# A change to a kernel

A Trainium2 kernel in Tile. Each change is traced through the code before it is run; then its result is given, and at the end why.

## The inputs

From the reference program:

~~~python
D_MODEL = 2048
BATCH = 1
SEQ = 256
DEPTH = 2
D_MIX = D_MODEL
DIFF_WIDTH = D_MIX // 2
DIFF_HEAD_DIM = 128
DIFF_V_DIM = 2 * DIFF_HEAD_DIM
DIFF_HEADS = DIFF_WIDTH // DIFF_V_DIM
MLA_V = 128
MLA_HEADS = (D_MIX - DIFF_WIDTH) // MLA_V
MLA_NOPE = 128
MLA_ROPE = 64
Q_LORA = D_MODEL // 4
KV_LORA = D_MODEL // 8
D_FF = 4 * D_MODEL
NUM_BUCKETS = 32
MAX_DISTANCE = 128
ROPE_THETA = 10000.0
Q_BLOCK = 128
EPS = 1e-6
DIFF_Q_COLS = DIFF_HEADS * 2 * DIFF_HEAD_DIM
DIFF_K_COLS = DIFF_HEADS * 2 * DIFF_HEAD_DIM
DIFF_V_COLS = DIFF_HEADS * DIFF_V_DIM
OFF_DQ = 0
OFF_DK = OFF_DQ + DIFF_Q_COLS
OFF_DV = OFF_DK + DIFF_K_COLS
OFF_CQ = OFF_DV + DIFF_V_COLS
OFF_CKV = OFF_CQ + Q_LORA
OFF_KR = OFF_CKV + KV_LORA
IN_COLS = OFF_KR + MLA_ROPE
kernel_name = "hybrid_diffattn_mla_encoder"
_drawn_inputs = setup_inputs
def setup_inputs(seed: int = 0) -> dict:
    key = jax.random.key(seed)
    ks = jax.random.split(key, 24)
    f32 = jnp.float32
    def nrm(k, shape, scale):
        return jax.random.normal(k, shape, f32) * scale
    x = jax.random.normal(ks[0], (BATCH, SEQ, D_MODEL), f32)
    c = jax.random.normal(ks[1], (BATCH, D_MODEL), f32)
    offset = jax.random.randint(ks[2], (BATCH,), 0, 1024, dtype=jnp.int32)
    positions = (offset[:, None] + jnp.arange(SEQ, dtype=jnp.int32)[None, :]).astype(jnp.int32)
    return {
        "x": x,
        "c": c,
        "positions": positions,
        "rel_bias_table": nrm(ks[3], (NUM_BUCKETS, DIFF_HEADS), 0.5),
        "w_ada": nrm(ks[4], (DEPTH, D_MODEL, 6 * D_MODEL), D_MODEL ** -0.5),
        "b_ada": nrm(ks[5], (DEPTH, 6 * D_MODEL), 0.02),
        "w_in": nrm(ks[6], (DEPTH, D_MODEL, IN_COLS), D_MODEL ** -0.5),
        "diff_lambda_q1": nrm(ks[7], (DEPTH, DIFF_HEAD_DIM), 0.1),
        "diff_lambda_k1": nrm(ks[8], (DEPTH, DIFF_HEAD_DIM), 0.1),
        "diff_lambda_q2": nrm(ks[9], (DEPTH, DIFF_HEAD_DIM), 0.1),
        "diff_lambda_k2": nrm(ks[10], (DEPTH, DIFF_HEAD_DIM), 0.1),
        "diff_subln_g": 1.0 + nrm(ks[11], (DEPTH, DIFF_V_DIM), 0.02),
        "q_norm_g": 1.0 + nrm(ks[12], (DEPTH, Q_LORA), 0.02),
        "w_uq": nrm(ks[13], (DEPTH, Q_LORA, MLA_HEADS * (MLA_NOPE + MLA_ROPE)), Q_LORA ** -0.5),
        "kv_norm_g": 1.0 + nrm(ks[14], (DEPTH, KV_LORA), 0.02),
        "w_ukv": nrm(ks[15], (DEPTH, KV_LORA, MLA_HEADS * (MLA_NOPE + MLA_V)), KV_LORA ** -0.5),
        "w_o": nrm(ks[16], (DEPTH, D_MIX, D_MODEL), D_MIX ** -0.5),
        "w_mlp_in": nrm(ks[17], (DEPTH, D_MODEL, D_FF), D_MODEL ** -0.5),
        "w_mlp_out": nrm(ks[18], (DEPTH, D_FF, D_MODEL), D_FF ** -0.5),
        "final_norm_g": 1.0 + nrm(ks[19], (D_MODEL,), 0.02),
    }
def setup_inputs(seed=0):
    import zlib
    import numpy as np
    out = dict(_drawn_inputs(seed))
    spreads = {}
    factors = {'diff_lambda_k1': 8.0,
     'diff_lambda_q2': 4.538,
     'diff_subln_g': 7.15,
     'q_norm_g': 8.0,
     'kv_norm_g': 8.0,
     'final_norm_g': 2.942}
    for name, (base, spread) in spreads.items():
        noise = np.random.default_rng([zlib.crc32(name.encode()), seed]).standard_normal(out[name].shape)
        drawn = base * np.exp(spread * noise) if base else spread * noise
        out[name] = __import__('jax').numpy.asarray(drawn.astype(out[name].dtype))
    for name, factor in factors.items():
        out[name] = (out[name] * factor).astype(out[name].dtype)
    return out
~~~

## The kernel

This version passes the check below. Parts that the changes do not touch are left out, as marked.

~~~python
import math
from contextlib import ExitStack
import numpy as np
import concourse.bass as bass
from concourse import mybir
from concourse.masks import make_identity
F32 = mybir.dt.float32
F32R = mybir.dt.float32r
I32 = mybir.dt.int32
AF = mybir.ActivationFunctionType
ALU = mybir.AluOpType
AX = mybir.AxisListType
P = 128
T = 256
D = 2048
NK = D // P
# ... lines 17 to 19 left out
DFF = 8192
NFB = DFF // D
EPS = 1e-6
INV_D = 1.0 / D
# ... lines 24 to 49 left out
def two_pi_parts():
    parts, rest = [], 2.0 * math.pi
    for _ in range(6):
        e = math.floor(math.log2(rest))
        q = 2.0 ** (e - 5)
        part = math.floor(rest / q) * q
        parts.append(part)
        rest -= part
    parts.append(rest)
    return parts
def consts():
    c = np.zeros((P, NCONST), np.float32)
    p = np.arange(P)
    c[p, C_DELTA + p % 32] = 1.0
    c[p, C_PERM + (p ^ 32)] = 1.0
    for g in range(8):
        for r in range(4):
            b = 4 * g + r
            n = b % 16
            lo, hi = BUCKET_FROM[n], BUCKET_FROM[n + 1] - 1
            sign = -1.0 if b < 16 else 1.0
            rows = slice(32 * r, 32 * r + 32)
            if b == 16:
                c[rows, C_CB + g], c[rows, C_W2 + g] = 0.0, -1.0
            else:
                c[rows, C_CB + g] = -sign * (lo + hi) / 2.0
                c[rows, C_W2 + g] = ((hi - lo) / 2.0 + 0.25) ** 2
    c[:, C_ONE : C_ONE + 2] = 1.0
    c[:32, C_ONE + 1] = 0.0
    c[:, C_FREQ] = np.asarray(INV_FREQ, np.float32)[p % 32]
    c[:, C_SGN] = np.where(p % 64 < 32, -1.0, 1.0)
# ... lines 81 to 88 stand in the diff
        self.nc, self.tc, self.io = tc.nc, tc, io
        pool = lambda name, bufs, **k: ctx.enter_context(tc.tile_pool(name=name, bufs=bufs, **k))
        self.cp = pool("cp", 1)
        self.wp = pool("wp", 4)
        self.up = pool("up", 40)
        self.tp = pool("tp", 6)
        self.sp = pool("sp", 8)
        self.pp = pool("pp", 8, space=bass.MemoryType.PSUM)
        self.dp = pool("dp", 1, space=bass.MemoryType.DRAM)
        self.ada_todo, self.ada_here, self.rate, self.credit = [], [], 0.0, 0.0
# ... lines 99 to 104 stand in the diff
        return f"{s}_{self.n}"
    def u(self, name, dt=F32):
        return self.up.tile([P, 2, T], dt, tag="u", name=self.name(name))
    def t(self, name, dt=F32):
        return self.tp.tile([P, 2, T], dt, tag="t", name=self.name(name))
    def s(self, name, n=2):
        return self.sp.tile([P, n], F32, tag=f"s{n}", name=self.name(name), bufs=8 if n < P else 1)
    def bank(self, name):
        return self.pp.tile([P, 2, T], F32, tag="b", name=self.name(name))
    def weights(self, src, width=2048, order=None):
        raw = self.raw(src, width)
        half = width // 2
        out = []
        for i in range(2):
            w, ins = self.part(raw, i, half, order and order[1], order and order[0])
            out.append(w)
        self.more_ada(ins)
        return out
    def part(self, raw, i, half, after=None, hi_after=None):
        v = raw[:, i * half : (i + 1) * half]
        hi = self.wp.tile([P, half], F32R, tag="hi", name=self.name("hi"), bufs=4)
        lo = self.wp.tile([P, half], F32R, tag="lo", name=self.name("lo"), bufs=4)
        ins = self.nc.scalar.activation(hi, v, AF.Copy)
        if hi_after is not None:
            self.behind(ins, hi_after)
        ins = self.nc.vector.tensor_tensor(lo, v, hi.bitcast(F32), ALU.subtract)
        if after is not None:
            self.behind(ins, after)
        return (hi, lo), ins
    def more_ada(self, after):
# ... lines 135 to 137 left out
        self.credit += self.rate
# ... lines 139 to 145 left out
    def parts(self, name):
        v = self.u(name, F32R)
        return v[:, 0], v[:, 1], v.rearrange("p a b -> p (a b)")
    def split(self, val, name, wide=False):
# ... lines 150 to 154 left out
        out = [self.parts(name) for _ in range(2)]
        for i, (hi, lo, _) in enumerate(out):
# ... lines 157 to 159 left out
    def mac(self, ps, w, c, m, x, first, last, shared=False, after=None):
        mm = self.nc.tensor.matmul
        hi, lo = w[0][:, c : c + m], w[1][:, c : c + m]
        ins = mm(ps, hi, x[0], start=first, stop=False, skip_group_check=shared)
        if after is not None:
            self.behind(ins, after)
        mm(ps, hi, x[1], start=False, stop=False, skip_group_check=shared)
        self.last_mac = mm(ps, lo, x[0], start=False, stop=last, skip_group_check=shared)
    def tile_cols(self, ps, src, xs, m=P):
        nk = len(xs)
        w = self.weights(src, nk * m)
        per = nk // 2
        for k in range(nk):
            self.mac(ps, w[k // per], (k % per) * m, m, xs[k], k == 0, k == nk - 1)
    def wides(self, srcs, xs):
        mm = self.nc.tensor.matmul
        nk = len(xs)
        per = nk // 2
        tiles = [(self.bank("ps"), self.weights(src, nk * P)) for src in srcs]
        part = lambda w, k, j: w[k // per][j][:, (k % per) * P : (k % per) * P + P]
        for ps, w in tiles:
            for k, x in enumerate(xs):
                mm(ps.rearrange("p a b -> p (a b)"), part(w, k, 0), x[2], start=k == 0, stop=False)
        for ps, w in tiles:
            for k, x in enumerate(xs):
                mm(ps[:, 0], part(w, k, 1), x[0], start=False, stop=k == nk - 1)
        return [ps for ps, _ in tiles]
    def pair(self, srcs, xs):
        ps = self.bank("ps")
        for j, src in enumerate(srcs):
            self.tile_cols(ps[:, j], src, xs)
# ... lines 191 to 193 left out
    def by_k_weights(self, srcs, n, whole, order=None):
        out = []
        for src in srcs:
# ... lines 197 to 201 left out
            else:
                w = self.weights(src, 2 * half, order)
            out.append((w, half))
        return out
    def by_k(self, banks, blocks, xs, k0, nk, n=4, whole=None, apart=False):
        for b, (w, half) in enumerate(blocks):
            for i in range(len(w) * half // (n * P)):
                k = k0 + i
                for j in range(n):
                    tile = n * b + j
                    ps, last = banks[tile // 2][:, tile % 2], k == nk - 1 and tile % 2 == 1
                    c = (i * n + j) * P
                    first = k == 0 and tile % 2 == 0
                    if whole:
                        v = w[c // half][:, c % half : c % half + P]
                        self.nc.tensor.matmul(ps, v, whole[k], start=first, stop=last, skip_group_check=True)
                    else:
                        other = self.last_mac if apart and b and i == 0 else None
                        self.mac(ps, w[c // half], c % half, P, xs[k], first, last, True, other)
    def wide_by_k(self, banks, blocks, xs, k0, nk):
        mm = self.nc.tensor.matmul
        n = len(banks)
        (w, half), = blocks
        groups = [range(n)] if k0 else [range(n // 2), range(n // 2, n)]
        last = None
        for g in groups:
            for i in range(2 * half // (n * P)):
                k = k0 + i
                x, _, both = xs[k]
                part = lambda j, h: w[(i * n + j) * P // half][h][:, (i * n + j) * P % half :][:, :P]
                for h in (1, 0) if k == 0 else (0, 1):
                    for j in g:
                        ps = banks[j]
# ... lines 235 to 239 left out
                        if last is not None:
                            self.behind(ins, last)
            last = ins
    def tokens_by_k(self, pss, w, xs, first, last):
        mm = self.nc.tensor.matmul
        for k, (x, (hi, lo)) in enumerate(zip(xs, w)):
            for t in range(2):
                xh, xl = (v[:, t * P : (t + 1) * P] for v in x[:2])
                ps = pss[t].rearrange("p a b -> p (a b)")
                mm(ps, xh, hi, start=first and k == 0, stop=False)
                mm(ps, xh, lo, start=False, stop=False)
                mm(ps, xl, hi, start=False, stop=last and k == len(xs) - 1)
    def rows_by_k(self, pss, w, xs, kq, ts=(0, 1)):
        mm = self.nc.tensor.matmul
        part = lambda i, h: w[i // 2][h][:, i % 2 * 512 : i % 2 * 512 + 512]
        for h in range(2):
            for i in range(4):
                for t in ts:
                    ps = pss[t].rearrange("p a b -> p (a b)")
                    c = slice(t * P, (t + 1) * P)
                    xh, xl, _ = xs[4 * kq + i]
                    if h == 0:
                        mm(ps, xh[:, c], part(i, 0), start=kq == 0 and i == 0, stop=False)
                        mm(ps, xl[:, c], part(i, 0), start=False, stop=False)
                    else:
                        self.last_mm = mm(ps, xh[:, c], part(i, 1), start=False, stop=kq == 3 and i == 3)
    def rows(self, src, xs, c, last=False):
        pss = [self.bank("pr") for _ in range(2)]
        for kq in range(2 if last else 4):
            if last and kq == 1:
                self.first_squares()
            self.rows_by_k(pss, self.weights(src[c, kq]), xs, kq)
        if last:
            self.quiet = True
            w = [self.weights(src[c, kq]) for kq in (2, 3)]
            for t in range(2):
                for kq in (2, 3):
                    self.rows_by_k(pss, w[kq - 2], xs, kq, (t,))
        return pss
    def small(self, src, xs, n):
        w = self.weights(src)
        nk = len(xs)
        per = nk // 2
        for j in range(n):
            if j % 2 == 0:
                ps = self.bank("pss")
            for k in range(nk):
                self.mac(ps[:, j % 2], w[k // per], (k % per) * n * P + j * P, P, xs[k], k == 0, k == nk - 1)
            if j % 2:
                yield ps
    def copy(self, ps, name, scale=1.0):
        t = self.u(name)
        self.nc.scalar.activation(t, ps, AF.Copy, scale=scale)
        return t
    def ada_plan(self):
        self.mod, self.macc = {}, {}
        for l in range(DEPTH):
            for g in range(6):
                self.mod[l, g] = self.cp.tile([P, NK], F32, name=f"mod{l}{g}")
                self.macc[l, g] = self.cp.tile([P, NK], F32, name=f"macc{l}{g}")
# ... lines 300 to 303 left out
    def ada_load(self):
        w = self.wp.tile([P, D], F32, tag="raw", name=self.name("ada"), bufs=5)
        l, g, i = self.ada_todo.pop(0)
        self.nc.sync.dma_start(w, self.io["w_ada"][l, NK * g + i])
# ... lines 308 to 314 left out
    def ada_sums(self, after=None):
        nc = self.nc
        for w, l, g, i in self.ada_here:
# ... lines 318 to 321 left out
            if after is not None:
                self.behind(ins, after)
            self.sums.append(ins)
            n = 1 if (l, i) in ((0, 0), (0, 1)) and g < 2 else 2
            if i % 2 or n == 1:
                c = slice(i + 1 - n, i + 1)
                v = V_BADA + 96 * l + NK * g + i + 1
# ... lines 329 to 345 left out
    def setup(self):
        nc, io, cp = self.nc, self.io, self.cp
        self.ada_plan()
        self.cond = cp.tile([P, D], F32, name="cond")
        ck = cp.tile([P, NK], F32, name="ck")
# ... lines 351 to 357 left out
        for h in range(2):
            for t in range(2):
                xt[t][h] = self.wp.tile([P, D // 2], F32, tag=("hi", "lo")[h], name=self.name("xt"), bufs=4)
                q = nc.scalar if (h, t) == (1, 0) else nc.sync
                ins = q.dma_start(xt[t][h], io["x"][t, :, D // 2 * h : D // 2 * h + D // 2])
                if q is nc.scalar:
# ... lines 364 to 383 left out
        self.x = cp.tile([P, NK, T], F32, name="x")
        self.xr = self.x.rearrange("p (a b) c -> p a (b c)", a=2)
        tot = self.sp.tile([P, 2, 2], F32, tag="s22", name="xsq")
        for h in range(2):
            for t in range(2):
                junk = self.bias[:, 2 * t : 2 * t + 2].rearrange("p a b c -> p (a b c)")
                ins = nc.scalar.activation(junk, xt[t][h], AF.Square, accum_out=tot[:, h, t : t + 1])
                self.behind(ins, cond_act)
        def turn(n, after=None, later=False):
# ... lines 393 to 399 left out
            def copy(after):
                ins = nc.scalar.activation(self.x[:, k : k + 2], ps, AF.Copy)
                if after is not None:
                    self.behind(ins, after)
            return copy if later else copy(after)
        return tot, turn
# ... lines 406 to 415 left out
        ps = self.bank("pl")[:, 0, :4]
# ... lines 417 to 460 left out
    def bias_rel(self, a, after=None):
# ... lines 462 to 464 left out
        for t in range(2):
# ... lines 466 to 468 left out
            if after is not None:
# ... lines 470 to 492 left out
    def bias_part(self, a):
        nc = self.nc
        lh, ll = self.bt[2:]
        ps = self.bank("pb")
        out = ps.rearrange("p a b -> p (a b)")
        for i, (g, oh) in enumerate(self.marks):
# ... lines 499 to 532 left out
    def sumsq(self, acc, val, alone=False):
# ... lines 534 to 540 left out
        if acc is None:
# ... lines 542 to 548 left out
    def rstd(self, acc, n, warm=False, after=None):
        nc = self.nc
        bank = self.bank("pn")
        ps, r = bank[:, 0, :2], self.s("rms")
        acc = acc[:2] + acc[3:]
        for i, a in enumerate(acc):
# ... lines 555 to 563 left out
        if after is not None:
# ... lines 565 to 568 left out
    def spread(self, out, r, tot, n):
        nc = self.nc
        self.last_sqrt = nc.scalar.activation(r, tot, AF.Sqrt, bias=self.eps, scale=1.0 / n)
# ... lines 572 to 578 left out
    def warm(self, ps, a, n, after=None):
        for _ in range(n):
            ins = self.nc.tensor.matmul(ps, self.ident, a[:, :P], start=True, stop=True)
            if after is not None:
# ... lines 583 to 589 left out
    def scaled(self, f, k, sh, sc, whole, between=None):
        nc = self.nc
        out = [self.parts("h") for _ in range(2)]
        for i, (hi, lo, _) in enumerate(out):
# ... lines 594 to 599 left out
        for i, (hi, lo, _) in enumerate(out):
            ins = nc.scalar.activation(hi, f[:, i], AF.Copy)
        if whole is not None:
            whole += [f[:, 0], f[:, 1]]
        def lows(after=None):
            for i, (hi, lo, _) in enumerate(out):
                low = nc.vector.tensor_tensor(lo, f[:, i], hi.bitcast(F32), ALU.subtract)
                if after is not None:
                    self.behind(low, after)
        return out, lows, ins
    def modulated(self, x, r, k, sh, sc, after=None, act=None):
        nc = self.nc
        t = self.t("ht")
        out = [self.parts("h") for _ in range(2)]
        for i, (hi, lo, _) in enumerate(out):
            c = slice(k + i, k + i + 1)
            ins = nc.vector.scalar_tensor_tensor(t[:, i], x[:, i], sc[:, c], r, ALU.mult, ALU.mult)
            if after is not None:
                self.behind(ins, after[0])
            self.last_h = nc.scalar.activation(hi, t[:, i], AF.Identity, bias=sh[:, c])
            if after is not None:
                self.behind(self.last_h, after[1])
            if act is not None:
# ... lines 623 to 630 left out
    def latent(self, vals, g, acc=None):
# ... lines 632 to 634 left out
        for b, v in enumerate(vals):
# ... lines 636 to 641 left out
    def norm_then_by_k(self, l, sh, sc, src):
        nc = self.nc
        end = self.last_mm
        raws = [self.raw(src[0, b], 1536) for b in range(2 - l)]
        parts = [self.part(raws[0], i, 768)[0] for i in range(2)]
        r, rb = self.s("rms"), self.bank("pn")[:, 0]
        x = [self.turned(0, end)]
# ... lines 649 to 661 left out
        h, gate, banks = [], None, None
        for p in range(8):
# ... lines 664 to 669 left out
            if p == 0:
                x += [self.turn_out(ps, False, self.last_h) for ps in late]
                banks = self.open_banks(6)
                gate = ins, self.last_turn
                for i in range(2, 2 * len(raws)):
                    w, ins = self.part(raws[i // 2], i % 2, 768, ins)
                    parts.append(w)
                blocks = [(parts[2 * b : 2 * b + 2], 768) for b in range(len(raws))]
            else:
                order = (self.last_h, ins) if p == 1 else None
                blocks = self.by_k_weights([src[p, b] for b in range(2 - l)], 6, False, order)
            if l == 0:
                self.by_k(banks, blocks, h, k, NK, 6, apart=p == 0)
            else:
                self.wide_by_k(banks, blocks, h, k, NK)
        return h, banks
    def first_norm_then_by_k(self, acc, src, n, fill, early):
# ... lines 687 to 697 left out
        self.behind(self.sums[0], self.last_rel)
        turned = [turn(i, later=True) for i in range(2)]
        ps, r, s = self.bank("pn")[:, 1], self.tp.tile([P, T], F32, tag="t", name=self.name("rstd")), self.s("rms")
        sum_x = nc.vector.tensor_tensor(s, acc[:, 0], acc[:, 1], ALU.add)
        low = self.last_low()
        root = self.spread(ps, s, s, D)
        for copy in turned:
            copy(self.last_sqrt)
        self.behind(sum_x, self.sums[0])
        self.behind(low, sum_x)
        self.behind(root, low)
        self.behind(self.sums[1], root)
# ... lines 710 to 712 left out
        banks = self.open_banks(2 * n)
        h, whole, made = [], [], []
        sh, sc = self.mod[0, 0], self.mod[0, 1]
        def ready(p):
# ... lines 717 to 721 left out
            self.behind(self.sums[-1], self.last_norm)
# ... lines 723 to 726 left out
        def first():
# ... lines 728 to 737 left out
        lows, blocks = first()
        for p in range(8):
            if p:
                blocks = self.by_k_weights([src[p, b] for b in range(2)], 2 * n, p < WHOLE)
# ... lines 742 to 749 left out
            if p < 7:
                lows = ready(p + 1)
                for ins in self.by_dve:
                    self.behind(ins, self.sums[-2])
                    self.behind(self.sums[-1], ins)
            if p == 0:
                for i in range(2):
                    self.by_k(banks, [([w[i]], 6 * P) for w, _ in blocks], h, i, NK, 2 * n, whole)
            else:
                self.by_k(banks, blocks, h, 2 * p, NK, 2 * n, whole if p < WHOLE else None)
# ... lines 760 to 770 left out
        return h, banks
    def layer(self, l, acc=None):
        nc, io = self.nc, self.io
# ... lines 774 to 777 left out
        def next_by_k(kqs):
            def f(h, whole=()):
                if not later:
                    later.extend(self.open_banks(2))
                for kq in kqs:
                    f32 = whole if 4 * kq + 4 <= len(whole) else None
                    blocks = self.by_k_weights([io["w_d"][l, kq]], 4, f32)
                    self.by_k(later, blocks, h, 4 * kq, NK, 4, f32)
            return f
        if l == 0:
            early = {p: next_by_k(kqs) for p, kqs in EARLY.items()}
            h, banks = self.first_norm_then_by_k(acc, io["w_a"], 3, fill, early)
        else:
            self.rate = RATE_K1
            h, banks = self.norm_then_by_k(l, 0, 1, io["w_a1"])
            nc.gpsimd.dma_start(self.row, self.bias_kept)
        done = sum(len(k) for k in EARLY.values()) if l == 0 else 0
        self.rate = RATE_A0 if l == 0 else RATE_A1
        if l == 0:
            cqr = [self.copy(ps, "cqr") for ps in banks[:2]]
            ckr = self.copy(banks[2], "ckr")
        else:
            cqr = [self.joined(banks[i : i + 2], self.u("cqr")) for i in (0, 2)]
            ckr = self.joined(banks[4:], self.u("ckr"))
# ... lines 802 to 809 left out
        def col(i, out, scale):
            def f():
                if l:
                    if i % 2 == 0:
                        ps = self.wides([io["w_t"][l, i + j] for j in range(2)], h)
                        out.append(self.joined(ps, self.u("k"), scale))
# ... lines 816 to 832 left out
        def up_v():
            w = self.weights(io["w_uv"][l])
            for cg in range(2):
                pss = [self.bank("pv") for _ in range(2)]
                self.tokens_by_k(pss, [[z[:, 512 * cg : 512 * cg + 512] for z in y] for y in w], ckv, True, True)
                vm.append([self.copy(ps, "vm") for ps in pss])
        def val(cg, kq):
            def f():
                if kq == 0:
                    self.pv = [self.bank("pv") for _ in range(2)]
                w = self.weights(io["w_dv"][l, cg, kq])
                w = [[z[:, 512 * j : 512 * j + 512] for z in y] for y in w for j in range(2)]
                self.tokens_by_k(self.pv, w, h[4 * kq : 4 * kq + 4], kq == 0, kq == 3)
                if kq == 3:
# ... lines 847 to 859 left out
        if l == 0:
            next_by_k(range(done, 4))(h)
            q += [self.copy(ps, "q", qs) for ps in banks[3:]]
        else:
            for i in range(0, 6, 2):
                q.append(self.joined(self.wides([io["w_q1"][i + j] for j in range(2)], h), self.u("q"), qs))
            later = self.open_banks(4)
            for kq in range(4):
                self.wide_by_k(later, self.by_k_weights([io["w_d"][l, kq]], 4, None), h, 4 * kq, NK)
# ... lines 869 to 872 left out
        else:
            kk.append(self.joined(later[:2], self.u("k"), -1.0))
            q.append(self.joined(later[2:], self.u("q"), qs))
        acc = None
        if l:
            self.rate = RATE_C1
# ... lines 879 to 881 left out
        for n, (i, dst, scale) in enumerate(order):
# ... lines 883 to 887 left out
        if l:
            self.rate = RATE_A2
        vals = [val(cg, kq) for cg in range(2) for kq in range(4)]
# ... lines 891 to 907 left out
        turn(2)()
        for f in mla[1:3]:
            f()
        up_q(1)
        turn(3)()
        for f in mla[3:6]:
            f()
        self.rate = RATE_V1 if l else RATE_V
        self.interleave(
            vals,
            mla[6:] + [av[0][0], av[1][0]],
        )
        self.rate = RATE_O1 if l else RATE_A0
        self.gate(l, 2)
        pss = [self.bank("pr") for _ in range(2)]
        self.rows_by_k(pss, self.weights(io["w_o"][l, 0, 0]), self.mo, 0)
        for f in (av[0][1], av[1][1], av[2][0], av[3][0]):
            f()
        self.rows_by_k(pss, self.weights(io["w_o"][l, 0, 1]), self.mo, 1)
        av[2][1]()
        av[3][1]()
        o = self.mo + o
        for kq in (2, 3):
            self.rows_by_k(pss, self.weights(io["w_o"][l, 0, kq]), o, kq)
        self.updates(pss, 0, True)
        for c in range(1, 4):
            self.updates(self.rows(io["w_o"][l], o, c, c == 3), c, True)
        self.quiet = False
        self.rate = RATE_K1 if l else RATE_K
        h, banks = self.norm_then_by_k(l, 3, 4, io["w_m0"] if l == 0 else io["w_m01"])
# ... lines 938 to 944 stand in the diff
        self.quiet = False
# ... lines 946 to 952 stand in the diff
                ps = self.wides([io["w_m10"][NK * fb + m + j - 12] for j in range(2)], h)
                for b in banks:
                    hid += self.relu2(b)
                banks = []
                hid += self.relu2(self.joined(ps, self.t("sum")))
# ... lines 958 to 1021 stand in the diff
                    wh, wl = (v[:, 512 * (c ^ i) : 512 * (c ^ i) + 512] for v in w[i])
                    for t in range(2):
                        xh, xl = (v[:, t * P : (t + 1) * P] for v in xs[k][:2])
                        mm(pss[c][t], xh, wh, start=k == 0, stop=False)
                        mm(pss[c][t], xl, wh, start=False, stop=False)
                        mm(pss[c][t], xh, wl, start=False, stop=k == last)
        for c in range(2):
            for t in range(2):
                y = flat(halves[c][t])
                self.nc.vector.tensor_tensor(y, pss[c][t], y, ALU.add)
    def seven(self, src, parts, r, sums, first, last):
        nc = self.nc
        add = nc.vector.tensor_tensor
        flat = lambda v: v.rearrange("p a b -> p (a b)")
        s = flat(self.t("comb"))
        (a11, a12), (a21, a22) = [[r[:, k, P * t : P * t + P] for k in range(2)] for t in range(2)]
        q = [s[:, P * i : P * i + P] for i in range(4)]
        add(q[2], a11, a21, ALU.subtract)
        add(q[0], a21, a22, ALU.add)
        add(q[1], q[0], a11, ALU.subtract)
        add(q[3], a12, q[1], ALU.subtract)
        hi, lo = flat(self.u("sh", F32R)), flat(self.u("sl", F32R))
        nc.scalar.activation(hi, s, AF.Copy)
        add(lo, s, hi.bitcast(F32), ALU.subtract)
        s1, s2, s3, s4 = [[v[:, P * i : P * i + P] for v in (hi, lo)] for i in range(4)]
        (h11, h12), (_, h22) = [[[v[:, P * t : P * t + P] for v in z[:2]] for z in parts] for t in range(2)]
        st = {}
        def product(x, w, i, p):
            ps = flat(sums[p - 1])
            wh, wl = (v[:, 512 * i : 512 * i + 512] for v in w)
            nc.tensor.matmul(ps, x[0], wh, start=first, stop=False)
            nc.tensor.matmul(ps, x[0], wl, start=False, stop=False)
            nc.tensor.matmul(ps, x[1], wh, start=False, stop=last)
        def five():
            if first:
                sums.extend(self.bank("pp") for _ in range(7))
            raw = self.raw(src, 2048)
            comb = self.wp.tile([P, 2048], F32, tag="raw", name=self.name("comb"), bufs=5)
            add(comb[:, :1024], raw[:, 512:1536], raw[:, :1024], ALU.subtract)
            add(comb[:, 1024:1536], raw[:, 1024:1536], comb[:, :512], ALU.subtract)
            add(comb[:, 1536:], comb[:, 1024:1536], raw[:, 1536:], ALU.subtract)
            w = self.part(raw, 0, 512)[0]
            product(h11, w, 0, 1)
            w = self.part(raw, 1, 1024)[0]
            product(h12, w, 1, 2)
            product(s4, w, 0, 3)
            w = self.part(comb, 0, 1024)[0]
            product(s1, w, 0, 5)
            product(s3, w, 1, 7)
            st["comb"] = comb
        def two():
            w = self.part(st["comb"], 1, 1024)[0]
            product(s2, w, 0, 6)
            product(h22, w, 1, 4)
        return [five, two]
    def four(self, sums):
        add = self.nc.vector.tensor_tensor
        p1, p2, p3, p4, p5, p6, p7 = sums
        c11, c12, c21, c22 = [self.t("y") for _ in range(4)]
        def first():
# ... lines 1082 to 1092 left out
        return first, [two, left, right], ([c11, c21], [c12, c22])
# ... lines 1094 to 1096 left out
    def final(self, pss, c):
        nc, fg = self.nc, self.cond
        if c == 0:
            nc.sync.dma_start(fg, self.io["fg"].broadcast_to([P, D]))
# ... lines 1101 to 1103 left out
        for t in range(2):
            self.update(pss[t].rearrange("p a b -> p (a b)"), t, c)
# ... lines 1106 to 1112 left out
        for t in range(2):
            r = self.rr[:, t : t + 1]
            parts = [self.xs_of(t, i) for i in range(4)]
            outs = [self.io["out"][t, :, 512 * i : 512 * i + 512] for i in range(4)]
            ins = nc.vector.tensor_scalar(parts[2], parts[2], r, None, ALU.mult)
            self.behind(ins, ready[1] if t else self.last_x)
            nc.sync.dma_start(outs[2], parts[2])
            other = nc.vector.scalar_tensor_tensor(parts[3], parts[3], r, fg[:, cols], ALU.mult, ALU.mult)
# ... lines 1121 to 1123 left out
            nc.sync.dma_start(outs[3], parts[3])
            for i in range(2):
                nc.scalar.activation(parts[i], parts[i], AF.Copy, scale=r)
                (nc.scalar if t else nc.sync).dma_start(outs[i], parts[i])
    def interleave(self, heavy, light):
        n, done = len(heavy), 0
        for i, f in enumerate(heavy):
            f()
            upto = (i + 1) * len(light) // n
            for g in light[done:upto]:
                g()
            done = upto
    def gate(self, l, g):
        self.ada_need(l, g, NK - 1)
        d = self.dp.tile([NK, P], F32, name=f"gate{l}{g}")
        ps, m = self.bank("pg")[:NK, 0, :P], self.s("modT", P)
        self.nc.tensor.transpose(ps, self.mod[l, g], self.ident)
        self.nc.scalar.activation(m[:NK], ps, AF.Copy)
        self.nc.gpsimd.dma_start(d, m[:NK])
        flat = d.rearrange("k p -> (k p)").unsqueeze(0)
        self.nc.gpsimd.dma_start(self.row, flat.broadcast_to([P, D]))
    def xs_of(self, t, c):
        return self.xr[:, t, 512 * c : 512 * c + 512]
    def update(self, y, t, c):
        nc = self.nc
        tmp = self.t("yg").rearrange("p a b -> p (a b)")
        nc.vector.tensor_tensor(tmp, y, self.row[:, 512 * c : 512 * c + 512], ALU.mult)
        x = self.xs_of(t, c)
        self.last_x = nc.vector.tensor_tensor(x, x, tmp, ALU.add)
    def updates(self, pss, c, last=False):
        for t in range(2):
            self.update(pss[t].rearrange("p a b -> p (a b)"), t, c)
# ... lines 1156 to 1162 stand in the diff
            junk, self.xs_of(t, c), AF.Square, accum_out=self.tot[:, 4 * t + c : 4 * t + c + 1]
        )
    def first_squares(self):
        nc, b = self.nc, self.base
        v = self.tot.rearrange("p (t c) -> p t c", t=2)
        nc.vector.tensor_tensor(b, v[:, :, 0], v[:, :, 1], ALU.add)
        nc.vector.tensor_tensor(b, b, v[:, :, 2], ALU.add)
        nc.vector.tensor_scalar(b, b, INV_D, EPS, ALU.mult, ALU.add)
    def roots(self, r, t):
# ... lines 1172 to 1177 stand in the diff
            out[:, t * P : (t + 1) * P], r[:, t : t + 1].broadcast_to([P, P]), self.ident,
            start=True, stop=True, skip_group_check=True,
        )
        self.behind(self.last_spread, after)
    def turn_in(self, p, after):
        ps = self.bank("tx")
        for i in range(2):
            k = 2 * p + i
            for t in range(2):
                ins = self.nc.tensor.transpose(
                    ps[:, i, t * P : (t + 1) * P], self.xr[:, t, k * P : (k + 1) * P], self.ident
                )
                self.behind(ins, after)
        self.last_turned = ins
        return ps
    def turn_out(self, ps, by_dve, behind):
        x = self.u("xT")
        if by_dve:
            ins = self.nc.vector.tensor_copy(x, ps)
        else:
            ins = self.nc.scalar.activation(x, ps, AF.Copy)
        if behind is not None:
            self.behind(ins, behind)
        self.last_turn = ins
        return x
    def turned(self, p, after, by_dve=False, behind=None):
        return self.turn_out(self.turn_in(p, after), by_dve, behind)
    def joined(self, ps, out, scale=1.0):
        for i in range(2):
            self.join(ps[i], out[:, i], scale)
        return out
    def join(self, ps, t, scale=1.0):
        self.nc.scalar.activation(t, ps[:, 0], AF.Copy, scale=scale)
        self.nc.vector.scalar_tensor_tensor(t, ps[:, 1], scale, t, ALU.mult, ALU.add)
    def relu2(self, ps):
        return self.split(self.relu(ps), "hid", True)
# ... lines 1214 to 1233 left out
        ps = self.bank("pqr")
# ... lines 1235 to 1276 left out
    def softmax_parts(self, s, least):
        nc = self.nc
        tot, r = self.s("tot"), self.s("r")
        for t in range(2):
            nc.scalar.activation(
                s[:, t], s[:, t], AF.Exp, bias=least[:, t : t + 1], scale=-1.0, accum_out=tot[:, t : t + 1]
            )
        nc.vector.reciprocal(r, tot)
# ... lines 1285 to 1312 left out
    def diff_steps(self, l, hd, at, v, out):
        nc = self.nc
        st = {}
        def values():
            po = self.bank("po")
            junk, tot, r = self.t("osq"), self.s("otot"), self.s("or")
# ... lines 1319 to 1325 left out
            for t in range(2):
                nc.scalar.activation(junk[:, t], po[:, t], AF.Square, accum_out=tot[:, t : t + 1])
            nc.scalar.activation(r, tot, AF.Sqrt, bias=self.eps, scale=1.0 / 256.0)
# ... lines 1329 to 1333 left out
        def turn():
            o = st["o"]
            pt = self.bank("pot")
            both = [self.parts("do") for _ in range(2)]
# ... lines 1338 to 1340 left out
            for d, (hi, lo, _) in enumerate(both):
# ... lines 1342 to 1346 left out
    def mla_steps(self, l, hm, qn, qr, kn, vm):
        nc = self.nc
        st = {}
        def scores():
            ps = self.bank("psm")
            s, mx = self.t("sm"), self.s("mxm")
            for t in range(2):
                c = slice(t * P, (t + 1) * P)
                rope = qr[hm // 4][hm % 2][:, (hm // 2) % 2, c]
                if l:
                    steps = [(rope, self.kr[:, 0]), (rope, self.kr[:, 1])]
                else:
                    steps = [(rope, self.kr[:, hm % 2])]
                steps.insert(len(steps) * t, (qn[hm // 2][:, hm % 2, c], kn[hm // 2][:, hm % 2]))
                for i, (w, x) in enumerate(steps):
                    nc.tensor.matmul(ps[:, t], w, x, start=i == 0, stop=i == len(steps) - 1)
# ... lines 1363 to 1385 left out
def _ktiles(w):
    k, n = w.shape
    return np.ascontiguousarray(w.reshape(k // P, P, n // P, P).transpose(2, 1, 0, 3)).reshape(n // P, P, k)
def _kquarters(w, c=512, per=4):
    k = w.shape[0] // P
    return np.ascontiguousarray(w.reshape(k // per, per, P, c).transpose(0, 2, 1, 3)).reshape(k // per, P, per * c)
def _kcols(w):
    return np.stack([_kquarters(np.ascontiguousarray(w[:, 512 * c : 512 * c + 512])) for c in range(w.shape[1] // 512)])
def _kblocks(w):
    b = w.reshape(-1, 2, P, 2, 512)
    return np.ascontiguousarray(np.concatenate([b[:, 0, :, 0], b[:, 0, :, 1], b[:, 1, :, 1], b[:, 1, :, 0]], 2))
def _layout(i):
    f = {k: np.asarray(v) for k, v in i.items()}
    a = {}
    a["x"] = np.ascontiguousarray(f["x"][0].reshape(2, P, D))
    a["ck"] = np.ascontiguousarray(f["c"].reshape(NK, P).T)
    pos = f["positions"][0]
    order = [j + 4 * t for j in range(4) for t in range(2)]
    posq = np.tile(pos.reshape(8, 32).T, (4, 1))[:, order]
    a["pos"] = np.ascontiguousarray(np.concatenate([np.broadcast_to(pos, (P, T)), posq], 1))
# ... lines 1406 to 1411 left out
    vec += [np.stack([f[f"diff_lambda_{a}{j}"][l] for a in "qk" for l in range(2) for j in (1, 2)], 1)]
    vec += [np.repeat(f["rel_bias_table"].reshape(8, 4, HD).transpose(1, 0, 2).reshape(4, 32), 32, 0)]
    a["vec"] = np.ascontiguousarray(np.concatenate(vec, 1))
    assert a["vec"].shape == (P, NVEC)
    a["fg"] = f["final_norm_g"].reshape(1, D)
    a["w_ada"] = np.ascontiguousarray(f["w_ada"].transpose(0, 2, 1)).reshape(2, 96, P, D)
    keep = {k: [] for k in ("w_d", "w_t", "w_kr", "w_dv", "w_uq", "w_uk", "w_uv", "w_o", "w_m2")}
    for l in range(2):
        w = f["w_in"][l]
        first = np.concatenate([w[:, 3072:3840], w[:, :768]], 1)
        if l == 0:
            a["w_a"] = np.stack([_kquarters(np.ascontiguousarray(first[:, 768 * j : 768 * j + 768]), 768, 2) for j in range(2)], 1)
        else:
            a["w_a1"] = _kquarters(np.ascontiguousarray(first[:, :768]), 768, 2)[:, None]
            a["w_q1"] = _ktiles(np.ascontiguousarray(first[:, 768:]))
        keep["w_t"].append(_ktiles(np.ascontiguousarray(w[:, 1280:2048])))
        keep["w_d"].append(_kquarters(np.concatenate([w[:, 1024:1280], w[:, 768:1024]], 1)))
        keep["w_kr"].append(_ktiles(np.concatenate([w[:, 3840:3904], w[:, 3872:3904], w[:, 3840:3872]], 1))[0])
        keep["w_dv"].append(np.stack([_kquarters(w[:, 2048 + 512 * g : 2560 + 512 * g]) for g in range(2)]))
        w = f["w_uq"][l].reshape(512, HM, 192)
        nope, rope = w[:, :, :128].reshape(512, 1024), w[:, :, 128:].reshape(512, 512)
        keep["w_uq"].append(np.concatenate([_kquarters(np.ascontiguousarray(z)) for z in (nope[:, :512], nope[:, 512:], rope)]))
        w = f["w_ukv"][l].reshape(256, HM, 256)
        keep["w_uk"].append(_kquarters(np.ascontiguousarray(w[:, :, :128]).reshape(256, 1024), 1024, 2)[0])
        keep["w_uv"].append(_kquarters(np.ascontiguousarray(w[:, :, 128:]).reshape(256, 1024), 1024, 2)[0])
        w = np.concatenate([f["w_o"][l][1024:], f["w_o"][l][:1024]])
        keep["w_o"].append(_kcols(w))
        w = f["w_mlp_in"][l]
        if l == 0:
            a["w_m0"] = np.stack([_kquarters(np.ascontiguousarray(w[:, 768 * j : 768 * j + 768]), 768, 2) for j in range(2)], 1)
        else:
# ... lines 1443 to 1449 stand in the diff
def kernel(**inputs):
    import concourse.bacc as bacc
    import concourse.tile as tile
    from concourse.bass_utils import run_bass_kernel_spmd
    nc = bacc.Bacc("TRN2", target_bir_lowering=False, num_devices=1)
    arrays, io = {}, {}
    for name, a in _layout(inputs).items():
        arrays[f"in_{name}"] = a
        io[name] = nc.dram_tensor(f"in_{name}", a.shape, mybir.dt.from_np(a.dtype), kind="ExternalInput").ap()
    io["out"] = nc.dram_tensor("out_y", (2, P, D), F32, kind="ExternalOutput").ap()
    with tile.TileContext(nc) as tc, ExitStack() as ctx:
        Trunk(ctx, tc, io).run()
    r = run_bass_kernel_spmd(nc, [arrays], core_ids=[0])
    y = r.results[0]["out_y"]
    return np.ascontiguousarray(y).reshape(1, T, D)
~~~

## The check

Each version is built for the chip and then run in the instruction-level simulator with its race detector on. The run must end, and the outputs must be finite and agree with the reference within bounds. A version can fail by a data race, a semaphore race, a deadlock, NaN or inf, wrong values, a read of memory that it has not written, or a refusal by the build. The simulator fills memory that was never written with NaN and refuses most reads of bytes that still belong to an earlier tile. Tile gives a tile its slot at its first write; tiles of one tag take their slots in the order in which the code first writes them, while other ready work may be reordered; a deadlock over slots is found when the kernel is built. The race detector takes semaphore waits and drains, with what follows from them, as order. Queue order serves between TensorE's matmuls and transposes, except in the row-tile case below; on another engine it does not order a compute instruction's write after an earlier compute instruction's read, whatever the distance. It also counts as data races, when nothing orders them, two engines on one PSUM bank and 32-partition quadrant, reads included; two matmuls from different row tiles of one tiling mode into one bank and quadrant; and two Pool instructions in which different Q7 cores both read or both write the same 16 partitions, the cores being counted from each operand's start partition. A wait on an engine's compute instruction covers its earlier compute instructions. Most reads of SBUF or PSUM bytes last written under another tensor's name are refused, padding included.

## Change 1, to the kernel above

~~~diff
--- before.py
+++ after.py
@@ -81,8 +81,9 @@
     return c
 EARLY = {4: (0, 1), 6: (2,)}
 WHOLE = 6
-RATE_A0, RATE_V, RATE_K, RATE_M = 1.1, 1.6, 0.6, 0.7
-RATE_K1, RATE_A1, RATE_C1, RATE_A2, RATE_V1, RATE_O1 = 0.0, 0.7, 0.25, 0.4, 1.1, 0.75
+RATE_A0, RATE_V, RATE_K, RATE_M = 1.1, 1.6, 0.6, 0.75
+RATE_P = 1.0
+RATE_K1, RATE_A1, RATE_C1, RATE_A2, RATE_V1, RATE_O1 = 0.0, 0.8, 0.3, 0.4, 1.2, 0.8
 FILL = "0|1|2|3||||rlm"
 class Trunk:
     def __init__(self, ctx, tc, io):
@@ -99,6 +100,7 @@
         self.sums, self.by_act, self.by_dve = [], [], []
         self.bias_out = None
         self.quiet = False
+        self.tot = None
         self.n = 0
     def name(self, s):
         self.n += 1
@@ -938,7 +940,7 @@
         self.rate = RATE_M
         if l:
             for fb in range(NFB):
-                self.block_by_seven(fb, h, banks)
+                self.block_by_seven(1, fb, fb, h, banks, len(banks))
                 banks = []
         else:
             self.mlp(h, banks)
@@ -946,7 +948,7 @@
     def mlp(self, h, banks):
         io = self.io
         late = []
-        for fb in range(NFB):
+        for fb in range(NFB - 1):
             hid = []
             done = 0 if fb else 12
             for m in range(done, NK, 2):
@@ -958,64 +960,76 @@
             if fb == 1:
                 self.gate(0, 5)
             for c in range(4):
-                pss = self.rows(io["w_m2"][0, fb], hid, c, fb == NFB - 1 and c == 3)
+                pss = self.rows(io["w_m2"][0, fb], hid, c)
                 if fb == 0:
                     late += [self.copy(ps, "y") for ps in pss]
                 else:
                     if late:
                         pss = [self.added(late.pop(0), ps) for ps in pss]
-                    self.updates(pss, c, fb == NFB - 1)
-    def block_by_seven(self, fb, h, banks):
+                    self.updates(pss, c)
+        self.block_by_seven(0, NFB - 1, NFB, h, [], NK // 2)
+    def block_by_seven(self, l, fb, b, h, banks, plain):
         io = self.io
         hid, steps, sums = [], [], []
-        plain = len(banks)
+        first = NK * fb - (6 if l else 12)
+        if l == 0:
+            self.rate = RATE_P
         for m in range(0, plain, 2):
-            hid += self.relu2(self.joined(banks[m : m + 2], self.t("sum")))
+            ps = banks[m : m + 2] or self.wides([io["w_m10"][first + m + j] for j in range(2)], h)
+            hid += self.relu2(self.joined(ps, self.t("sum")))
+        if l == 0:
+            self.rate = 0.0
         for m in range(plain, NK, 2):
             both = self.t("sum")
             for j in range(2):
-                ps = self.wides([io["w_m11"][NK * fb + m + j - 6]], h)[0]
+                ps = self.wides([io[f"w_m1{l}"][first + m + j]], h)[0]
                 self.join(ps, both[:, j])
                 if m > plain + 2:
                     steps.pop(0)()
             r = self.relu(both)
             parts = self.split(r, "hid", True)
             hid += parts
-            steps += self.seven(io["w_ms"][fb, m // 2], parts, r, sums, m == plain, m == NK - 2)
+            steps += self.seven(io["w_ms"][b, m // 2], parts, r, sums, m == plain, m == NK - 2)
         for f in steps:
             f()
-        if fb == 0:
+        if l == 0:
+            self.rate = RATE_M
+        elif fb == 0:
             self.gate(1, 5)
         end = fb == NFB - 1
-        done = self.final if end else self.updates
+        if end and l == 0:
+            done = lambda pss, c: self.updates(pss, c, True)
+        else:
+            done = self.final if end else self.updates
         first, adds, halves = self.four(sums)
         first()
         light = adds + [lambda c=c: done(halves[c], c) for c in range(2)]
         pss = [self.bank("pr") for _ in range(2)]
         for kq in range(4):
-            self.rows_by_k(pss, self.weights(io["w_m2"][1, fb, 2, kq]), hid, kq)
+            self.rows_by_k(pss, self.weights(io["w_m2"][l, fb, 2, kq]), hid, kq)
             if kq < 3 or not plain:
                 light.pop(0)()
         done(pss, 2)
         if plain:
-            self.both_by_k([self.weights(io["w_ms"][fb, m // 2]) for m in range(0, plain, 2)], hid, halves)
+            self.both_by_k(b, plain // 2, hid, halves)
             light.pop(0)()
         if end:
             light.pop(0)()
-            pss = self.rows(io["w_m2"][1, fb], hid, 3, True)
+            pss = self.rows(io["w_m2"][l, fb], hid, 3, True)
         else:
             pss = [self.bank("pr") for _ in range(2)]
             for kq in range(4):
-                self.rows_by_k(pss, self.weights(io["w_m2"][1, fb, 3, kq]), hid, kq)
+                self.rows_by_k(pss, self.weights(io["w_m2"][l, fb, 3, kq]), hid, kq)
                 if light:
                     light.pop(0)()
         done(pss, 3)
-    def both_by_k(self, ws, xs, halves):
+    def both_by_k(self, b, n, xs, halves):
         mm = self.nc.tensor.matmul
         flat = lambda v: v.rearrange("p a b -> p (a b)")
         pss = [[flat(self.bank("pr")) for _ in range(2)] for _ in range(2)]
-        last = 2 * len(ws) - 1
-        for j, w in enumerate(ws):
+        last = 2 * n - 1
+        for j in range(n):
+            w = self.weights(self.io["w_ms"][b, j])
             for i in range(2):
                 k = 2 * j + i
                 for c in range(2):
@@ -1156,7 +1170,7 @@
             if last:
                 self.squares(t, c)
     def squares(self, t, c):
-        if (t, c) == (0, 0):
+        if self.tot is None:
             self.tot, self.base = self.s("xsq", 8), self.s("base", 2)
         junk = self.t("sq").rearrange("p a b -> p (a b)")
         self.last_square = self.nc.scalar.activation(
@@ -1172,6 +1186,8 @@
         root = self.nc.scalar.activation(
             r[:, t : t + 1], self.tot[:, 4 * t + 3 : 4 * t + 4], AF.Sqrt, bias=self.base[:, t : t + 1], scale=INV_D
         )
+        if t == 1:
+            self.tot = None
         return root, self.nc.vector.reciprocal(r[:, t : t + 1], r[:, t : t + 1])
     def spread_one(self, out, r, t, after):
         self.last_spread = self.nc.tensor.matmul(
@@ -1443,7 +1459,8 @@
             a["w_m01"] = _kquarters(np.ascontiguousarray(w[:, :768]), 768, 2)[:, None]
         a[f"w_m1{l}"] = _ktiles(np.ascontiguousarray(w[:, 1536 - 768 * l :]))
         keep["w_m2"].append(np.stack([_kcols(f["w_mlp_out"][l][D * b : D * b + D]) for b in range(NFB)]))
-    a["w_ms"] = np.stack([_kblocks(f["w_mlp_out"][1][D * b : D * b + D, :1024]) for b in range(NFB)])
+    blocks = [(1, b) for b in range(NFB)] + [(0, NFB - 1)]
+    a["w_ms"] = np.stack([_kblocks(f["w_mlp_out"][l][D * b : D * b + D, :1024]) for l, b in blocks])
     for k, v in keep.items():
         a[k] = np.stack(v)
     return a
~~~

### Trace

1. The diff, in order.
- Rates: `RATE_M`, `RATE_A1`, `RATE_C1`, `RATE_V1` and `RATE_O1` rise; `RATE_P = 1.0` is new. They pace the `w_ada` loads (tag "raw").
- `__init__`: `self.tot = None`.
- `layer`: `block_by_seven(1, fb, fb, h, banks, len(banks))`.
- `mlp`: loops over `NFB - 1` blocks, then calls `block_by_seven(0, NFB - 1, NFB, h, [], NK // 2)`; `rows` and `updates` lose their last-block argument.
- `block_by_seven`: takes l, weight block b and the plain count; indices come from `first`; plain pairs may come from `wides`; rates switch for l == 0; `done` gets an l == 0 end form.
- `both_by_k`: makes its weights inside the loop (tags "raw", "hi", "lo").
- `squares` and `roots`: `tot` is allocated when None and cleared after t == 1 (tag "s8").
- `_layout`: `w_ms` grows from 4 to 5 blocks.

2. DRAM indices. `_ktiles(w[:, 1536:])` for layer 0 has (8192 - 1536)/128 = 52 tiles. With l = 0, fb = 3, `first` = 48 - 12 = 36. Plain trips m = 0, 2, 4, 6 use tiles 36 to 43; the seven trips m = 8 to 14 use 44 to 51. The last is 51, inside. For l = 1, `first` = 16*fb - 6 repeats the old `NK * fb + m + j - 6`. The f-string gives "w_m10" or "w_m11", and both names are made by ``a[f"w_m1{l}"]``.

3. `w_ms`. The list is (1,0), (1,1), (1,2), (1,3), (0,3), so index 4 is layer 0's block 3, which is the b passed. Each entry is `_kblocks` of 2048 rows by 1024 columns: eight pairs of [128, 2048]. m // 2 runs 4 to 7 in `seven`, j runs 0 to 3 in `both_by_k`. Pieces are k0c0, k0c1, k1c1, k1c0; `512 * (c ^ i)` with i = 1, c = 0 gives the second piece of the second half, k1c0. Right. x index `2 * j + i` runs 0 to 7, `last` = 7, so stop falls on the final plain tile. Columns 0 to 1023 get plain tiles 0 to 7 by `both_by_k` and 8 to 15 by the seven products; columns 2 and 3 use all 16 entries of `hid` through `w_m2[l, fb, 2 or 3]`. The sum is complete.

4. Plain inputs. `banks[m : m + 2] or self.wides(...)`: could an empty slice reach the wrong layer's weights? In layer 1, fb = 0 has six banks and plain = 6, so slices are never empty; later blocks have plain = 0 and skip the loop. In layer 0 the slice is always empty and `wides` returns two banks, which `joined` consumes as it did in `mlp`.

5. PSUM, eight banks. In layer 0 the first `five` is popped when `m > plain + 2`, at m = 12, j = 0, after that trip's one-bank `wides` and its `join`. Seven banks for `sums` plus one rotating bank make eight. Four `seven` calls leave eight steps; m = 12 and 14 pop four and `for f in steps` runs four. `first=m == plain` holds at m = 8, whose steps run first, so sums start with start=True; m = 14 stops them. Nothing earlier keeps a bank: the pss of blocks 0 to 2 are consumed by `copy`, `added` or `updates`.
`both_by_k` takes four banks after two, left and right have been popped at kq = 0, 1, 2, the same sequence as layer 1's block 0.

6. Tag "u", 40 slots. `h` holds 16. Block 3 writes 8 for plain `hid`, then four times 2 `hid` plus `sh` and `sl`: 8 + 16 = 24, total 40 even with no release. The previous block's 16 `hid` tiles end with its last `rows`, which needs nothing from block 3. `late`'s eight are popped during fb = 1. No cycle.

7. Tag "t", six slots. `four` keeps four "y" tiles. The new end form adds "yg" and "sq" per token half: 4 + 2 = 6. The next "yg" needs the previous one read by the add into x; the next "sq" needs the previous Square done. Neither waits on a later write. The temporaries in `four` are left out but are all popped or started before `done(pss, 2)`.

8. Tag "raw", five slots, and "hi"/"lo", four. An outstanding ada tile, `five`'s raw, `comb` and one weight raw come to four in the printed interplay; the rate is 0.0 in the seven part, so no new credit accrues there. `both_by_k` now takes 2 hi at a time instead of listing all weights first: for layer 0, j = 0, 1 fill four slots, j = 2 waits on matmuls already written. Eased, not tightened.

9. `tot`. Does the first use in layer 0's end block find a tile? Attention's `self.updates(pss, 0, True)` allocates at (0,0). The norm's `roots` for t == 1 sets None (its calls stand in left-out lines, so their order is not shown). Then `done(pss, 2)` calls `squares(0, 2)` first: under the old test it would have written into a stale tile, but `if self.tot is None` allocates. After it come c = 0 (pop after `both_by_k`), c = 1 (pop under `if end`), then `rows(..., 3, True)`. At kq = 1 `first_squares` reads columns 0, 1, 2 of both halves; all six are written by then. Column 3 follows in `done(pss, 3)`, and `roots` reads 4*t + 3. Every column is written before its read. In `roots` the clear comes after `self.tot` was used to build the Sqrt.

10. Light list. Three adds and two done calls: kq 0 to 2 pop three, kq = 3 pops none as plain = 8, then one and one. No pop from empty and nothing left over. `done` is a lambda over (pss, c), and `lambda c=c: done(halves[c], c)` binds c. `first` is rebound to `four`'s function only after the integer's last use.

11. Gate and ada. `gate(0, 5)` at fb == 1 fills `self.row`, still wanted by block 3; the branch `if l == 0: self.rate = RATE_M` skips `gate(1, 5)`, so the row survives. Layer 0's MLP credit was 114 calls × 0.7 = 80 (116 calls, the last two under `self.quiet`). Now fb 0 to 2 make 84 calls × 0.75 = 63, the plain part 8 × 1.0, the tail 10 × 0.75 = 7.5 (12 calls, the last two under `self.quiet`): about 79. `gate` calls `ada_need`, whose body is left out; the amount is nearly unchanged. `self.quiet`, set by `rows(..., True)`, is reset by the context line after the block.

12. Norm hand-over: `last_mm`, `last_x` and `last_square` come from c = 3, last as before. Numerically the seven-product form over four pairs is the one layer 1 uses on up to eight, with hi and lo splits, so a gross change of value is not expected.

13. No fault found. The riskiest new access is the read of `tot` columns in `first_squares` with columns coming in the order 2, 0, 1; `if self.tot is None` and the two pops ahead of `rows` close it. What remains is the left-out code of `roots`' callers and the ada pacing. The forecast is a pass.

Verdict before the run: it passes the check (chance of passing: 83 in 100).

### Result

The version passed the check. It also gave the right result on a Trainium2 chip.

## Why change 1 passed

A near version read memory that it had not written, or went out of bounds:

~~~text
RuntimeError: Attempt to read data for sbuf tensor xsq_1766_9630 (id: 1604) accessed memory that's uninitialized
~~~

From that version to this one:

~~~diff
--- before.py
+++ after.py
@@ -101,4 +101,5 @@
         self.bias_out = None
         self.quiet = False
+        self.tot = None
         self.n = 0
     def name(self, s):
@@ -1170,5 +1171,5 @@
                 self.squares(t, c)
     def squares(self, t, c):
-        if (t, c) == (0, 0):
+        if self.tot is None:
             self.tot, self.base = self.s("xsq", 8), self.s("base", 2)
         junk = self.t("sq").rearrange("p a b -> p (a b)")
@@ -1186,4 +1187,6 @@
             r[:, t : t + 1], self.tot[:, 4 * t + 3 : 4 * t + 4], AF.Sqrt, bias=self.base[:, t : t + 1], scale=INV_D
         )
+        if t == 1:
+            self.tot = None
         return root, self.nc.vector.reciprocal(r[:, t : t + 1], r[:, t : t + 1])
     def spread_one(self, out, r, t, after):
~~~

The layer 0 end block now runs through `block_by_seven`, so its columns finish in another order. `done(pss, 2)` comes first, then `done(halves[c], c)` for c = 0 and 1, then `done(pss, 3)`. `squares` therefore meets (0, 2) first.

Under the near version's `if (t, c) == (0, 0):`, the Squares of column 2 go into the tile left from the attention norm. The call for (0, 0) then makes a new "xsq" tile, which receives columns 0, 1 and 3 only. `first_squares` runs before column 3 and adds `v[:, :, 2]`, which nobody wrote in that tile. The message's uninitialized "xsq" fits; that this add is the reader is likely, since no instruction is named.

In the kernel before the change the old test was safe in layer 0's MLP, because `self.updates(pss, c, fb == NFB - 1)` ran c from 0 to 3.

Here `if self.tot is None:` allocates at whichever column comes first. `self.tot = None` in `__init__` serves the first norm that `squares` feeds, and the clear under `if t == 1:` in `roots` makes the next norm start a fresh tile. The rule, that a version can fail by a read of memory that it has not written, comes from the check and the message. The chip run was also right.

The trace in hindsight. The forecast was right. Step 9 decided it: it ran the order 2, 0, 1, 3 and saw that under the old test column 2 "would have written into a stale tile", the near version's fault. The recounts hold: 52 tiles with 51 the last used, 40 "u" slots, 116 old MLP weight calls, and 63 + 8 + 7.5 = 78.5 of credit. Step 9 rested on the left-out callers of `roots`, and step 11 on the left-out bodies of `more_ada` and `ada_need`; the pass settles both doubts for this version.

To carry over. When a change reorders the column blocks that feed a shared accumulator tile, check whether its allocation is tied to a fixed index such as (0, 0), and list which columns are written to the new tile before its first reader.
